# A change to a kernel

A Trainium2 kernel in raw Bass. Each change is traced through the code before it is run; then its result is given, and at the end why.

## The inputs

From the reference program:

~~~python
D_MODEL = 1024
BATCH = 1
SEQ = 256
DEPTH = 2
DEC_BATCH = 8
DEC_SEQ = 1
PAST_LEN = 1024
PAGE_SIZE = 128
N_A_LAYERS = DEPTH // 2
N_B_LAYERS = DEPTH - N_A_LAYERS
D_PLE = 256
D_FF = 2816
EPS = 1e-6
SSM_EXPAND = 2
D_INNER = SSM_EXPAND * D_MODEL
SSM_HEAD_DIM = 64
SSM_HEADS = D_INNER // SSM_HEAD_DIM
SSM_GROUPS = 8
HEADS_PER_GROUP = SSM_HEADS // SSM_GROUPS
D_STATE = 128
CONV_W = 4
CONV_DIM = D_INNER + 2 * SSM_GROUPS * D_STATE
SSD_CHUNK = 128
ATT_HEAD_DIM = 64
ATT_HEADS = D_MODEL // ATT_HEAD_DIM
ATT_KV_HEADS = 4
ATT_GROUP = ATT_HEADS // ATT_KV_HEADS
WINDOW = 128
Q_BLOCK = 128
ROPE_THETA = 10000.0
kernel_name = "yoco_mamba2_swa_sink_macaron_decoder_step"
F32 = jnp.float32
~~~

The reference program's inputs, by name, type and shape:

~~~text
x_prompt: float32 [1, 256, 1024]
x_sample: float32 [8, 1, 1024]
state_ssm: float32 [1, 8, 32, 64, 128]
state_conv: float32 [1, 8, 3, 4096]
cache_k: float32 [8, 128, 4, 64]
cache_v: float32 [8, 128, 4, 64]
p_prompt: float32 [2, 1, 256, 256]
p_sample: float32 [2, 8, 1, 256]
ffn1_norm: float32 [2, 1024]
ffn1_wi: float32 [2, 1024, 5632]
ffn1_wo: float32 [2, 2816, 1024]
mix_norm: float32 [2, 1024]
ffn2_norm: float32 [2, 1024]
ffn2_wi: float32 [2, 1024, 5632]
ffn2_wo: float32 [2, 2816, 1024]
ple_norm: float32 [2, 1024]
ple_gate: float32 [2, 1024, 1024]
ple_proj: float32 [2, 256, 1024]
ssm_in: float32 [1, 1024, 6176]
ssm_conv_w: float32 [1, 4, 4096]
ssm_conv_b: float32 [1, 4096]
ssm_dt_bias: float32 [1, 32]
ssm_a_log: float32 [1, 32]
ssm_d: float32 [1, 32]
ssm_norm: float32 [1, 2048]
ssm_out: float32 [1, 2048, 1024]
kv_norm: float32 [1024]
w_kv: float32 [1024, 512]
k_norm: float32 [64]
w_q: float32 [1, 1024, 1024]
q_norm: float32 [1, 64]
attn_sinks: float32 [1, 16]
w_o: float32 [1, 1024, 1024]
~~~

## The kernel

This version passes the check below. Parts that the changes do not touch are left out, as marked.

~~~python
from contextlib import ExitStack
import numpy as np
import concourse.bass as bass
from concourse import mybir
F32 = mybir.dt.float32
F32R = mybir.dt.float32r
ACT = mybir.ActivationFunctionType
ALU = mybir.AluOpType
AX = mybir.AxisListType
P = 128
D = 1024
KT = D // P
T = 256
SEQS = 8
N = T + SEQS
FT = 2816 // P
EPS = 1e-6
HEADS = 32
XT = 16
G = 8
CT = 32
WINDOW = 128
AH = 16
RING = 4
# ... lines 25 to 31 stand in the diff
    U0[_name] = sum(n for _, n in STAGES[:len(U0)])
A0, _a = {}, 0
for _name, _n in STAGES:
    A0[_name] = _a
    if not (_name[:3] in ("f1o", "f2o") or _name in ("sout", "o")):
        _a += 4 * _n if _name[:2] == "pp" else _n
A0["end"] = _a
BSTAGE = {"f1o0": 0, "sout": 1, "f2o0": 2, "f1o1": 3, "o": 4, "f2o1": 5}
NORM = {"f1i0": 0, "sin": 1, "f2i0": 2, "pg0": 3, "f1i1": 4, "q": 5, "f2i1": 6, "pg1": 7}
POOLED = ["f1i0", "sin", "pg0", "f1i1", "q", "f2i1", "pg1"]
XREADY = {"f1i0": 0, "sin": 8, "f2i0": 16, "pg0": 24, "f1i1": 32, "q": 40, "f2i1": 48, "pg1": 56}
HREADY = {"f1o0": 0, "sout": FT, "f2o0": FT + XT, "f1o1": 2 * FT + XT, "o": 3 * FT + XT, "f2o1": 3 * FT + XT + 8}
HEAD_TILES, HEAD_BATCH = 10, 5
# ... lines 45 to 51 left out
NV = 269 + AH
# ... lines 53 to 55 left out
SIN = [("dt", 0)] + [("z", _t) for _t in Z_FIRST]
for _g in range(G):
    SIN += [("conv", 4 * _g + _k) for _k in range(4)] + [("z", _t) for _t in Z_AFTER[_g]]
CONV_TILE = [t_ for _g in range(G) for t_ in (16 + _g, 24 + _g, 2 * _g, 2 * _g + 1)]
# ... lines 60 to 67 left out
NORM_AT = [t_ + 1 for t_ in GATE_AT]
# ... lines 69 to 76 left out
    return H0_BUF[:g + 1].count(H0_BUF[g])
def late_unit(n):
    if n < 17:
        return U0["f2i0"] + 10 + 2 * n
# ... lines 81 to 86 stand in the diff
                 y_out, ssm_p, conv_t, kv_p, ssm_s, conv_h, k_old, v_old, kv_new):
    dtx_rows = nc.dram_tensor("dtx_rows", (G, SEQS * 256), F32, kind="Internal").ap()
    stat_rows = nc.dram_tensor("stat_rows", (G, N), F32, kind="Internal").ap()
    with ExitStack() as ctx:
# ... lines 91 to 101 left out
        with nc.sbuf_tensor("under", [P, 2 * FT * N], F32) as under:
# ... lines 103 to 108 left out
        hh = sb("hh", [P, FT, N], F32R)
        hl = sb("hl", [P, FT, N], F32R)
        xact = sb("xact", [P, CT, N])
        with nc.sbuf_tensor("xh2", [P, KT, N], F32R) as xh2, nc.sbuf_tensor("xl2", [P, KT, N], F32R) as xl2:
            pass
        zs = sb("zs", [P, XT, N])
        ph = sb("ph", [P, 2, N], F32R)
        pl = sb("pl", [P, 2, N], F32R)
# ... lines 117 to 121 left out
        gsq = sb("gsq", [P, 2, N])
        small = sb("small", [P, 1024])
        bank = [ctx.enter_context(nc.psum_tensor(f"bank{b}", [P, 512], F32)) for b in range(8)]
# ... lines 125 to 131 left out
        lo_ready = sem("lo_ready")
        unit_used = sem("unit_used")
        a_free = sem("a_free")
# ... lines 135 to 148 left out
        p_landed = sem("p_landed")
        ph_ready = sem("ph_ready")
        pl_ready = sem("pl_ready")
        pj_done = sem("pj_done")
        sig_done = sem("sig_done")
        dve_step = sem("dve_step")
# ... lines 155 to 254 left out
        zf = zs[:, :, :].rearrange("p k n -> p (k n)")
        convs = zf[:, 8 * N:8 * N + 768].rearrange("p (k w s) -> p k w s", k=CT, w=3)
        dgl = xact[0:64, 15, 0:256].rearrange("p (s h) -> p s h", s=SEQS)
# ... lines 258 to 264 left out
        late = xact[:, 16:32, :].rearrange("p k n -> p (k n)")
        late_low = xact[:, 0:16, :].rearrange("p k n -> p (k n)")
# ... lines 267 to 271 left out
        guf = gu[:, :, :].rearrange("p k n -> p (k n)")
        h1, hist = guf[:, 0:256], guf[:, 256:512].rearrange("p (k s) -> p k s", k=CT)
        dsum = [guf[:, 512 + 32 * b:544 + 32 * b].rearrange("p (k s) -> p k s", k=4) for b in range(2)]
        w1 = [guf[:, 576 + 16 * b:592 + 16 * b].rearrange("p (k s) -> p k s", k=2) for b in range(2)]
# ... lines 276 to 282 stand in the diff
        kc = xf[:, 14 * N:14 * N + 2048].rearrange("p (k s w) -> p k s w", k=2, s=SEQS)
        vc = xf[:, 22 * N:22 * N + 2048].rearrange("p (s n) -> p s n", s=SEQS)
        o32 = zs[:, 0, 0:KT * SEQS].rearrange("p (k s) -> p k s", k=KT)
        zb = zs[:, 8:16, :].rearrange("p k n -> p (k n)")
# ... lines 287 to 290 left out
        nsink = small[:, 30:30 + AH]
# ... lines 292 to 294 left out
        def link(eng, step, count, ins):
            count[0] += 1
            ins.then_inc(step, 1)
            eng.wait_ge(step, count[0])
        @block.sync
        def _(sp):
# ... lines 301 to 307 left out
            with sp.Fori(1, NU // RING) as i:
                for s in range(RING):
                    sp.wait_ge(lo_ready, i * RING + (s - RING + 1))
                    sp.dma_start(raw[:, s, :], weights[bass.ds(i * RING + s, 1)].rearrange("u p n -> p (u n)")).then_inc(raw_landed[s], 16)
            for u in range(NU // RING * RING, NU):
                sp.wait_ge(lo_ready, u - RING + 1)
# ... lines 314 to 319 left out
        def _(pe):
            pe.sem_inc(unit_used, RING)
            def split_products(out, w, tile, rh, rl, start, stop):
                c = slice(tile * P, tile * P + P)
                pe.matmul(out, whi[:, w, c], rh, start=start, stop=False)
                pe.matmul(out, whi[:, w, c], rl, start=False, stop=False)
                return pe.matmul(out, wlo[:, w, c], rh, start=False, stop=stop)
            def unit_a(stage, i, j, b_wait=None, x_wait=False, rh=xh, rl=xl, kv_wait=False, banks=4):
                u, _, s = unit(U0[stage], i, j)
                out = bank[(A0[stage] + j) % banks]
                pe.wait_ge(lo_ready, u + 1)
                pe.wait_ge(a_free, A0[stage] + j + 4 * i + 5 - banks)
                if b_wait is not None:
                    pe.wait_ge(b_free, 8 * b_wait + (A0[stage] + j) % 4 + 1)
                for k in range(KT):
# ... lines 335 to 338 left out
                    mm = split_products(out[:, 0:N], s, k, rh[:, k, :], rl[:, k, :], k == 0, k == KT - 1)
                mm.then_inc(unit_used, 1)
            def sums(stage, b_wait=None):
# ... lines 342 to 350 left out
                for k in range(tiles):
                    mm = pe.matmul(bank[4][:, 0:N], ones, sq3[:, k, :], start=k == 0, stop=k == tiles - 1)
                mm.then_inc(sums_done, 1)
# ... lines 354 to 363 left out
            def head_sum_(n_):
# ... lines 365 to 367 left out
                pe.matmul(bank[5][0:20, 0:N], cs[:, C_WIN + 18 - 2 * n_:C_WIN + 38 - 2 * n_], aw[:, n_ % 2, :],
                          start=n_ in (0, HEAD_BATCH), stop=n_ in (HEAD_BATCH - 1, HEAD_TILES - 1)).then_inc(head_sum, 1)
            def head_spread(n_):
# ... lines 371 to 375 left out
                for b in range(2):
                    mm = pe.matmul(bank[6 + n_ % 2][64 * b:64 * b + 64, 0:N], ident[0:20, 2 * n_ + b:2 * n_ + b + 1].to_broadcast([20, 64]),
                                   aw[0:20, 3, :], start=True, stop=True)
                mm.then_inc(head_bc, 1)
            def head_rot(n_, tile):
                pe.wait_ge(head_n, n_ + 1)
                if n_ > 0:
                    pe.wait_ge(roped, n_)
                pe.matmul(bank[4][:, 0:N], rot, tile, start=True, stop=True).then_inc(rot_done, 1)
# ... lines 385 to 391 stand in the diff
                    hs = slice(64 * b, 64 * b + 64)
                    c_ = 8 * q + 4 * kp
                    mm = pe.matmul(bank[b][:, c_:c_ + 4], kc[hs, kp, q, :], qf[hs, 4 * kp:4 * kp + 4, T + q], start=True, stop=True)
                if q == SEQS - 1 and kp == 1:
                    mm.then_inc(dec_p, 1)
            def decode_values(q):
                if q == 0:
                    pe.wait_ge(dec_d, 4)
                for kp in range(2):
                    for b in range(2):
                        c_ = 8 * q + 4 * kp
                        mm = pe.matmul(bank[0][64 * b:64 * b + 64, c_:c_ + 4], vc[:, q, 64 * (2 * kp + b):64 * (2 * kp + b) + 64],
                                       pTd[:, 64 * b + c_:64 * b + c_ + 4], start=True, stop=True)
                if q == SEQS - 1:
                    mm.then_inc(dec_p, 1)
# ... lines 407 to 422 left out
            def ffn_in(stage, b_wait, aside=None, **ops):
                first_units(stage, 4, b_wait, **ops)
                if aside:
                    aside()
                with pe.Fori(1, 2 * FT // RING) as i:
                    for j in range(RING):
                        unit_a(stage, i, j, **ops)
            def unit_b(stage, u, s, kt, where, order, first, hready):
                pe.wait_ge(lo_ready, u + 1)
# ... lines 432 to 434 left out
                for m in order:
                    if first and m == 0:
                        pe.wait_ge(a_free, A0[where] + 4)
                    if first and m == 2 and stage == "o":
                        pe.wait_ge(hl_ready, HREADY[stage] + KT)
                    mm = split_products(bank[m][:, 0:N], s, m, rh, rl, first, False)
                mm.then_inc(unit_used, 1)
            def sout_part(j, tiles, last=False):
                pe.wait_ge(lo_ready, U0["sout"] + j + 1)
                pe.wait_ge(hl_ready, HREADY["sout"] + j + 1)
                for m in tiles:
                    mm = split_products(bank[m][:, 0:N], (U0["sout"] + j) % RING, m, hh[:, j, :], hl[:, j, :], j == 0, False)
                if last:
                    mm.then_inc(unit_used, 1)
            def stage_b(stage, n, after, begun=0):
                h0_ = HREADY[stage]
                if not begun:
                    u, _, s = unit(U0[stage], 0, 0)
# ... lines 453 to 455 left out
                with pe.Fori(0, loops) as i:
                    for j in range(begun, RING + begun):
                        u, _, s = unit(U0[stage], i, j)
                        unit_b(stage, u, s, i * RING + j, after, range(8), False, i * RING + (h0_ + j + 1))
                for j in range(begun + loops * RING, n - 2):
                    u, _, s = unit(U0[stage], 0, j)
                    unit_b(stage, u, s, j, after, range(8), False, h0_ + j + 1)
                pe.wait_ge(lo_ready, U0[stage] + n)
                pe.wait_ge(hl_ready, h0_ + n)
                for m in range(KT):
                    for j in (n - 2, n - 1):
                        mm = split_products(bank[m][:, 0:N], (U0[stage] + j) % RING, m, hh[:, j, :], hl[:, j, :], False, j == n - 1)
                    if m < KT - 1:
                        mm.then_inc(b_done, 1)
                mm.then_inc(unit_used, 2)
            def embed(stage, layer):
                pe.wait_ge(pl_ready, layer + 1)
                for j in range(2):
                    u, _, s = unit(U0[stage], 0, j)
                    pe.wait_ge(lo_ready, u + 1)
                    for m in range(4):
                        a = A0[stage] + 4 * j + m
                        pe.wait_ge(a_free, a + 1)
# ... lines 479 to 484 stand in the diff
                if c == 0:
                    pe.wait_ge(conv_act, 4 * g + 4)
                if k > 0:
                    pe.wait_ge(ssd_read, k)
                pe.matmul(bank[4][:, 0:128], xact[:, 16 + g, r], xact[:, 24 + g, r], start=True, stop=True)
                pe.transpose(bank[4][:, 128:256], xact[:, 16 + g, r], ident)
                pe.transpose(bank[4][:, 256:384], xact[:, 2 * g, r], ident)
                pe.transpose(bank[4][:, 384:512], xact[:, 2 * g + 1, r], ident).then_inc(ssd_in, 1)
# ... lines 493 to 500 left out
            def chunk_out(k):
# ... lines 502 to 514 left out
                mm = pe.matmul(bank[3][:, 0:256], cbb[k % 2][:, 128:256], xte[k % 2], start=True, stop=True)
                if c == 1:
                    mm = pe.matmul(bank[3][:, 256:512], xact[:, 24 + g, 128:256], h1, start=True, stop=True)
                mm.then_inc(ssd_part, 1)
            def add_inter(g):
                pe.wait_ge(ssd_isc, g + 1)
                for n_ in range(2):
                    mm = pe.matmul(bank[6][:, 256 * n_ + 128:256 * n_ + 256], isc[:, 128 * n_:128 * n_ + 128], ident,
                                   start=False, stop=True, skip_group_check=True)
                mm.then_inc(ssd_tr, 1)
            def decode_rows(g):
# ... lines 526 to 530 left out
                for q in range(SEQS):
                    mm = pe.matmul(bank[7][32 * (q % 4):32 * (q % 4) + 32, 256 * (q // 4):256 * (q // 4) + 256],
                                   dact[:, g, 1, q:q + 1].to_broadcast([P, 32]), h0buf[H0_BUF[g]][:, 256 * q:256 * q + 256], start=True, stop=True)
                mm.then_inc(h0_used, 1)
# ... lines 535 to 547 left out
            def norm_sums(g):
# ... lines 549 to 553 left out
                pe.matmul(rows, ones[:, 0:32], gsq[:, 0, :], start=True, stop=True).then_inc(gated_sum, 1)
            def sin_unit(j):
                u, _, s = unit(U0["sin"], 0, j)
                out = bank[sin_bank(j)]
                pe.wait_ge(lo_ready, u + 1)
                if j < 7:
                    pe.wait_ge(b_free, sin_bank(j) + 1)
                else:
                    pe.wait_ge(a_free, A0["sin"] + (j - 2 if j < 9 else j + 3))
                for k in range(KT):
                    if j == 0:
                        pe.wait_ge(xl_ready, XREADY["sin"] + k + 1)
                    mm = split_products(out[:, 0:N], s, k, xh[:, k, :], xl[:, k, :], k == 0, k == KT - 1)
                mm.then_inc(unit_used, 1)
# ... lines 568 to 573 left out
            def pre_sums():
                pe.wait_ge(pre_d, 1)
                for c in range(2):
# ... lines 577 to 579 left out
                    mm = pe.matmul(bank[2][:, 128 * c:128 * c + 128], da4[c], tri, start=True, stop=True)
                mm.then_inc(pre_p, 1)
# ... lines 582 to 617 left out
            pe.wait_ge(a_free, A0["f2i0"] + 4)
# ... lines 619 to 632 left out
            ffn_in("f2i0", 1, dtx_rows_out)
            embed("pp0", 0)
            stage_b("f2o0", FT, "pg0")
            first_units_p("pg0", 2)
            ffn_in("f1i1", None, rh=xh2, rl=xl2)
            for j in range(4):
                unit_a("kv", 0, j, kv_wait=(j == 0))
            stage_b("f1o1", FT, "q")
            for t in range(HEAD_TILES + 6):
                if t < KT:
                    unit_a("q", 0, t, 3 if t < 4 else None, x_wait=(t == 0))
                if t == 0:
                    pe.wait_ge(b_free, 8 * 4)
                    for c in range(2):
                        for n_ in range(2):
                            mm = pe.transpose(bank[7][:, 256 * c + 128 * n_:256 * c + 128 * n_ + 128], vf[:, n_, 128 * c:128 * c + 128], ident)
                    mm.then_inc(v_tr, 1)
                if t == 1:
# ... lines 651 to 656 stand in the diff
                    head_rot(t - 6, kf[:, t - 6, :] if t < 8 else qf[:, t - 8, :])
                if t in (12, 13, 14):
                    for q in range(3 * (t - 12), min(3 * (t - 11), SEQS)):
                        decode_scores(q, 0)
            def scores(e):
                t, b = e // 2, e % 2
                hs = slice(64 * b, 64 * b + 64)
                if e == 0:
                    pe.wait_ge(roped, HEAD_TILES)
# ... lines 666 to 670 left out
            def transposes(e):
# ... lines 672 to 674 left out
                for n_ in range(3):
                    mm = pe.transpose(bank[6 + e % 2][:, 128 * n_:128 * n_ + 128], sm[e % 3][:, 128 * n_:128 * n_ + 128], ident)
                mm.then_inc(p_tr, 1)
            def weighted_sum(e):
                t, b = e // 2, e % 2
# ... lines 680 to 685 stand in the diff
                pe.matmul(ob[:, 128:256], vtok[:, 0, v_], pT_[e % 2][:, 128:256], start=True, stop=False)
# ... lines 687 to 692 stand in the diff
                    transposes(e - 2)
                if 0 <= e - 3:
                    weighted_sum(e - 3)
                if e + 2 < AH:
                    scores(e + 2)
                decode_step(e)
# ... lines 699 to 705 stand in the diff
        def _(act):
            steps = [0]
            def round_unit(u, q, s):
                act.wait_ge(raw_landed[s], q * 16 + 16)
                act.wait_ge(unit_used, u + 1)
                act.activation(whi[:, s, :], raw[:, s, :], ACT.Copy).then_inc(hi_ready, 1)
            def ahead(stage, i, j):
                if U0[stage] + RING + j < NU:
                    round_unit(*unit(U0[stage] + RING, i, j))
            def late_outers(u):
                for n in range(8 * SEQS):
                    q, k = n // 8, n % 8
                    if k < 4 and late_unit(n) == u:
                        if k == 0:
                            act.wait_ge(late_b_in[q % 2], 16 * (q // 2 + 1))
                        for i in (2 * k, 2 * k + 1):
                            part = late_b(q)[:, 256 * i:256 * i + 256]
                            act.activation(part, part, ACT.Copy, scale=dact[:, q, 0, i:i + 1]).then_inc(late_outer, 1)
            def ahead_all(stage, n, late_work=False):
                n -= 2
                if late_work:
                    for j in range(n):
                        ahead(stage, 0, j)
                        late_outers(U0[stage] + j)
# ... lines 730 to 736 left out
            def high_x(m, gain, xh=xh):
                act.activation(xh[:, m, :], x[:, m, :], ACT.Copy, scale=vs[:, gain + m:gain + m + 1]).then_inc(xh_ready, 1)
# ... lines 739 to 750 left out
            def root(stage):
                act.wait_ge(sums_done, NORM[stage] + 1)
                act.activation(rstd[:, :], bank[4][:, 0:N], ACT.Sqrt, scale=1.0 / D, bias=eps).then_inc(std_ready, 1)
            def ffn_in(stage, out, ffn, aside=None, late_work=False):
                def silu(i, p):
                    act.wait_ge(a_free, A0[stage] + 4 * i + 2 * p + 1 + 4)
                    act.activation(gu[:, 2 * p, :], gu[:, 2 * p, :], ACT.Silu).then_inc(silu_done, 1)
                def round_h(i, p):
                    act.wait_ge(h_ready, FT * ffn + 2 * i + p + 1)
                    dst = hh[:, 2 * i + p, :] if isinstance(i, int) else hh[:, bass.ds(2 * i + p, 1), :].rearrange("p a n -> p (a n)")
                    act.activation(dst, gu[:, 2 * p + 1, :], ACT.Copy).then_inc(hh_ready, 1)
                ahead(stage, 0, 0)
                ahead(stage, 0, 1)
                if stage in NORM:
                    root(stage)
                act.preload_act_table(ACT.Silu)
                silu(0, 0)
                ahead(stage, 0, 2)
                round_h(0, 0)
                silu(0, 1)
                ahead(stage, 0, 3)
                round_h(0, 1)
                if aside:
                    aside()
                def body(i, at):
                    ahead(stage, i, 0)
                    silu(i, 0)
                    at(0)
                    ahead(stage, i, 1)
                    round_h(i, 0)
                    at(1)
                    ahead(stage, i, 2)
                    silu(i, 1)
                    at(2)
                    ahead(stage, i, 3)
                    round_h(i, 1)
                    at(3)
                if late_work:
                    for i in range(1, 2 * FT // RING):
                        body(i, lambda j: late_outers(U0[stage] + 4 * i + j))
                else:
                    with act.Fori(1, 2 * FT // RING) as i:
                        body(i, lambda j: None)
            def gates(gate, layer, gain):
                root(gate)
                for j in range(KT + 2):
                    if j < KT:
                        ahead(gate, 0, j)
                        act.wait_ge(a_free, A0[gate] + j + 1 + 4)
# ... lines 800 to 805 left out
            def split_p(layer):
                act.wait_ge(p_landed, 16 * (layer + 1))
                act.activation(ph[:, :, :], gsq[:, :, :], ACT.Copy).then_inc(ph_ready, 1)
            def head_square(n_, tile, a):
                act.wait_ge(a_free, a + 1 + 4)
# ... lines 811 to 815 left out
            def head_root(batch):
                act.wait_ge(head_sum, HEAD_TILES if batch else HEAD_BATCH)
# ... lines 818 to 835 left out
            act.activation(xact[:, 9, 0:66], xact[:, 9, 0:66], ACT.Exp).then_inc(dt_a_step, 1)
            act.preload_act_table(ACT.Silu)
            def tap_last(s_, c):
                act.wait_ge(a_free, A0["sin"] + s_ + 1 + 4)
                act.activation(xact[:, CONV_TILE[c], 0:T], xraw[:, c % 4, 3:3 + T], ACT.Identity,
                               scale=vs[:, V_CW + 3 * CT + c:V_CW + 3 * CT + c + 1], bias=vs[:, V_CB + c:V_CB + c + 1]).then_inc(conv_first, 1)
            def conv_silu(c):
                act.wait_ge(conv_sum, 3 * c + 3)
                act.activation(xact[:, CONV_TILE[c], 0:T], xact[:, CONV_TILE[c], 0:T], ACT.Silu).then_inc(conv_act, 1)
            def zsilu(s_, t):
                act.wait_ge(a_free, A0["sin"] + s_ + 1 + 4)
                act.activation(zs[:, t, :], zs[:, t, :], ACT.Silu).then_inc(z_silu, 1)
# ... lines 848 to 850 left out
            def select(k):
# ... lines 852 to 854 left out
                act.activation(diffLg[k % 2], diffL[c].bitcast(F32), ACT.Copy, scale=cs[:, C_SEL + g:C_SEL + g + 1]).then_inc(ssd_sel, 1)
# ... lines 856 to 862 left out
            def copy_rows(g):
# ... lines 864 to 866 left out
                act.activation(crow, bank[7][:, 0:512], ACT.Copy).then_inc(dec_copied, 1)
            def high_z(t):
                act.wait_ge(gn_ready, t + 1)
                act.activation(hh[:, t, :], zs[:, t, :], ACT.Copy).then_inc(hh_ready, 1)
            for s_ in range(SLOTS):
# ... lines 872 to 887 left out
                if s_ == PRE_AT - 1:
                    act.wait_ge(dt_d_step, DT_STEPS)
                    for q in range(4):
                        r, c = slice(32 * q, 32 * q + 32), slice(66 * q, 66 * q + 66)
                        act.activation(dd[0:32, c], xact[r, 8, 0:66], ACT.Copy)
                        ins = act.activation(dd[32:64, c], xact[r, 14, 0:66], ACT.Copy)
                    ins.then_inc(dt_a_step, 1)
                    for c in range(2):
                        act.activation(diffR[c][64:128].rearrange("p (k l) -> p k l", k=4),
                                       cs[64:128, C_IND:C_IND + 4].unsqueeze(2).to_broadcast([64, 4, P]), ACT.Copy)
                        act.activation(diffL[c][0:64], ones[0:64], ACT.Copy)
                if s_ == PRE_AT + 3:
                    act.wait_ge(pre_p, 2)
                    act.activation(cum4, bank[2][:, 0:256], ACT.Copy).then_inc(pre_a, 1)
# ... lines 902 to 910 left out
                if s_ in GATE_AT:
# ... lines 912 to 915 left out
                    act.activation(gsq[:, :, :], zs[:, 2 * g:2 * g + 2, :], ACT.Square).then_inc(gated_sq, 1)
# ... lines 917 to 936 left out
            act.dma_start(gsq[:, :, :], pT[0]).then_inc(p_landed, 16)
            def dtx_copy():
                act.wait_ge(dtx_tr, 1)
                act.activation(dtxt, bank[5][:, 0:P], ACT.Copy).then_inc(dtx_row, 1)
            ffn_in("f2i0", "f2o0", 1, lambda: [dtx_copy(), split_p(0)], late_work=True)
            for j in range(2):
                ahead("pp0", 0, j)
                late_outers(U0["pp0"] + j)
            ahead_all("f2o0", FT, late_work=True)
            split_x(G_PLE, 2, "f2o0", FT)
            gates("pg0", 0, G_F1 + 8)
            def kv_high():
                for m in range(KT):
                    act.activation(xh[:, m, :], x[:, m, :], ACT.Copy, scale=vs[:, G_KV + m:G_KV + m + 1]).then_inc(kvh_ready, 1)
            ffn_in("f1i1", "f1o1", 2, kv_high, late_work=True)
# ... lines 952 to 958 stand in the diff
                    ahead("q", 0, t)
                if t == 1:
# ... lines 961 to 967 stand in the diff
                act.activation(dm[:, 3:4], dm[:, 1:2], ACT.Exp, bias=vs[:, V_SINKD:V_SINKD + 1]).then_inc(dec_a, 1)
            for e in range(AH + 4):
                if 0 <= e - 3 < AH:
                    n_ = e - 3
# ... lines 972 to 974 left out
                    act.activation(pT_[n_ % 2], bank[6 + n_ % 2][:, 0:384], ACT.Copy).then_inc(p_read, 1)
                if e == 7:
                    decode_exp()
                if e < AH:
# ... lines 979 to 983 left out
                if e == 15:
                    act.wait_ge(dec_d, 5)
                    act.activation(hh[:, 0:KT, T:N], o32, ACT.Copy).then_inc(dec_o, 1)
                if e >= 5 and e % 2 == 1:
                    t = (e - 5) // 2
                    act.wait_ge(pv_done, 2 * t + 2)
# ... lines 990 to 999 stand in the diff
        @block.vector
        def _(dve):
            steps = [0]
            def low_unit(u, q, s):
                dve.wait_ge(hi_ready, u + 1)
                dve.tensor_tensor(wlo[:, s, :], raw[:, s, :], whi[:, s, :].bitcast(F32), ALU.subtract).then_inc(lo_ready, 1)
            def ahead(stage, i, j):
                if U0[stage] + RING + j < NU:
                    low_unit(*unit(U0[stage] + RING, i, j))
# ... lines 1009 to 1020 left out
            def add_b(stage, n, scale, gain, after):
                b = BSTAGE[stage]
                for m in range(KT):
                    if m < 7:
                        dve.wait_ge(b_done, 7 * b + m + 1)
                    else:
                        dve.wait_ge(unit_used, U0[stage] + n + RING)
# ... lines 1028 to 1034 left out
            def row_factor(stage):
                dve.wait_ge(std_ready, NORM[stage] + 1)
                link(dve, dve_step, steps, dve.reciprocal(rstd[:, :], rstd[:, :]))
            def take(dst, stage, j, i=0):
                dve.wait_ge(unit_used, U0[stage] + j + 4 * i + 1 + RING)
                src = bank[sin_bank(j) if stage == "sin" else (A0[stage] + j) % 4]
                dve.tensor_tensor(dst, src[:, 0:N], rstd[:, :], ALU.mult).then_inc(a_free, 1)
            def ffn_in(stage, out, ffn, aside=None, late_groups=0):
# ... lines 1043 to 1046 left out
                def hidden(i, p):
                    dve.wait_ge(silu_done, FT * ffn + 2 * i + p + 1)
                    dve.wait_ge(a_free, A0[stage] + 4 * i + 2 * p + 2 + 4)
# ... lines 1050 to 1087 left out
                with dve.Fori(7 if late_groups else 1, 2 * FT // RING) as i:
                    body(i)
            def embed(stage, layer):
                for j in range(2):
                    for m in range(4):
                        if m < 3:
# ... lines 1094 to 1106 stand in the diff
                    if j < KT:
                        take(gu[:, j % 4, :], gate, j)
                    if 1 <= j <= KT:
                        gated_add(j - 1)
                    if j < KT:
                        ahead(gate, 0, j)
                    if gain is not None and j >= 3:
                        low_x(j - 3, gain, XREADY["f1i1"], xh2, xl2)
# ... lines 1115 to 1118 left out
            def low_p(layer):
                dve.wait_ge(ph_ready, layer + 1)
                dve.tensor_tensor(pl[:, :, :], gsq[:, :, :], ph[:, :, :].bitcast(F32), ALU.subtract).then_inc(pl_ready, 1)
# ... lines 1122 to 1128 left out
            def rope(n_, tile):
                dve.wait_ge(rot_done, n_ + 1)
                dve.tensor_tensor(aw[:, 2, :], bank[4][:, 0:N], sinT, ALU.mult)
                link(dve, dve_step, steps, dve.tensor_tensor(tile, tile, cosT, ALU.mult))
                dve.tensor_tensor(tile, tile, aw[:, 2, :], ALU.add).then_inc(roped, 1)
            dve.sem_inc(a_free, 4)
# ... lines 1135 to 1140 left out
            ffn_in("f1i0", "f1o0", 0)
            ahead_all("f1o0", FT)
            add_b("f1o0", FT, 0.5, G_MIX, "sin")
            dve.memset(xraw[:, :, 0:3], 0.0)
            t_, e_, m_, r_, q_, s2_, a_ = (xact[:, 8 + k, 0:66] for k in range(7))
            n_dt = [0]
            def dt_step(ins):
                link(dve, dt_d_step, n_dt, ins)
            def dt_take():
                dve.wait_ge(unit_used, U0["sin"] + 1 + RING)
                for q in range(4):
                    r, c = slice(32 * q, 32 * q + 32), slice(66 * q, 66 * q + 66)
                    ins = dve.tensor_tensor(t_[r], bank[0][r, c], rstd[r, c], ALU.mult)
                ins.then_inc(a_free, 1)
                dve.wait_ge(a_free, A0["sin"] + 1 + 4)
                dt_step(dve.tensor_scalar(t_, t_, vs[:, V_DTB:V_DTB + 1], None, ALU.add))
                dt_step(dve.scalar_tensor_tensor(out=e_, in0=t_, scalar=-1.0, in1=t_, op0=ALU.mult, op1=ALU.min))
                dt_step(dve.tensor_scalar(m_, t_, 0.0, None, ALU.max))
# ... lines 1159 to 1191 left out
            def pre_tokens():
# ... lines 1193 to 1197 left out
                for k in (0, 32):
                    ins = dve.tensor_tensor(dgl[k:k + 32], ident[k:k + 32, k:k + 32].unsqueeze(1).to_broadcast([32, SEQS, HEADS]),
                                            dd[k:k + 32, T:N].unsqueeze(2).to_broadcast([32, SEQS, HEADS]), ALU.mult)
                ins.then_inc(pre_d, 1)
            def pre_sums():
# ... lines 1203 to 1210 left out
                for k in (32, 96):
                    ins = dve.tensor_tensor(cum4[k:k + 32], bank[2][k:k + 32, 0:256], cum4[k:k + 32].bitcast(F32), ALU.subtract)
# ... lines 1213 to 1272 left out
            def finish(g):
                dve.wait_ge(ssd_tr, g + 1)
                for n_ in range(2):
                    xt_ = xact[:, 2 * g + n_, 0:T]
                    ins = dve.scalar_tensor_tensor(out=xt_, in0=xt_, scalar=vs[:, V_D + 2 * g + n_:V_D + 2 * g + n_ + 1],
                                                   in1=bank[6][:, 256 * n_:256 * n_ + 256], op0=ALU.mult, op1=ALU.add)
                ins.then_inc(ssd_y, 1)
            def low_z(t):
                dve.wait_ge(hh_ready, HREADY["sout"] + t + 1)
                dve.tensor_tensor(hl[:, t, :], zs[:, t, :], hh[:, t, :].bitcast(F32), ALU.subtract).then_inc(hl_ready, 1)
            def gate(g):
# ... lines 1284 to 1286 left out
                dve.tensor_tensor(zs[:, 2 * g:2 * g + 2, :], zs[:, 2 * g:2 * g + 2, :], xact[:, 2 * g:2 * g + 2, :], ALU.mult).then_inc(gated, 1)
# ... lines 1288 to 1290 left out
            def normed(t):
                dve.scalar_tensor_tensor(out=zs[:, t, :], in0=zs[:, t, :], scalar=vs[:, V_NG + t:V_NG + t + 1],
                                         in1=xact[:, t // 2 * 2, :], op0=ALU.mult, op1=ALU.mult).then_inc(gn_ready, 1)
# ... lines 1294 to 1361 left out
            ffn_in("f2i0", "f2o0", 1, lambda: low_p(0))
            embed("pp0", 0)
            ahead_all("f2o0", FT)
            add_b("f2o0", FT, 0.5, G_PLE, "pg0")
            gates("pg0", 0, G_F1 + 8)
            ffn_in("f1i1", "f1o1", 2, lambda: [low_kv(m) for m in range(KT)], late_groups=6)
            dve.wait_ge(late_out[1], 16 * SEQS // 2)
            for j in range(4):
                take((kf if j < 2 else vf)[:, j % 2, :], "kv", j)
                ahead("kv", 0, j)
            ahead_all("f1o1", FT)
            add_b("f1o1", FT, 0.5, G_MIX + 8, "q")
            for t in range(HEAD_TILES + 6):
                if t == 1:
                    row_factor("q")
                    take(qf[:, 0, :], "q", 0)
                    take(qf[:, 1, :], "q", 1)
                    dve.wait_ge(v_tr, 1)
# ... lines 1380 to 1385 stand in the diff
                    rope(t - 6, kf[:, t - 6, :] if t < 8 else qf[:, t - 8, :])
                if t < KT:
                    ahead("q", 0, t)
                if t == HEAD_BATCH - 1:
                    head_inverse(0)
                if t == HEAD_TILES - 1:
                    head_inverse(1)
            def decode_step(n_):
# ... lines 1394 to 1400 left out
                elif n_ == 2:
                    dve.tensor_scalar(dS[:, 0:128], bank[0][:, 128:256], SCALE, None, ALU.mult)
                    dve.tensor_scalar(dS[0:64, 128:129], bank[0][0:64, 256:257], SCALE, None, ALU.mult)
                    link(dve, dve_step, steps, dve.tensor_scalar(dS[64:128, 128:129], bank[1][64:128, 256:257], SCALE, None, ALU.mult))
                    link(dve, dve_step, steps, dve.tensor_reduce(dm[:, 0:1], dS, AX.X, ALU.max))
                    link(dve, dve_step, steps, dve.tensor_scalar(dm[:, 0:1], dm[:, 0:1], vs[:, V_SINKD:V_SINKD + 1], None, ALU.max))
# ... lines 1407 to 1409 left out
                else:
                    for b in range(2):
                        hs = slice(64 * b, 64 * b + 64)
                        od3 = od[hs, :].rearrange("p (s k i) -> p s k i", s=SEQS, k=2)
                        link(dve, dve_step, steps, dve.tensor_tensor(od3, bank[1][hs, 128 + 64 * b:192 + 64 * b].rearrange("p (s k i) -> p s k i", s=SEQS, k=2),
                                                                     vf[hs, :, T:N].rearrange("p k s -> p s k").unsqueeze(3).to_broadcast([64, SEQS, 2, 4]), ALU.mult))
                        ins = dve.tensor_tensor(o32[hs].rearrange("p (k i) s -> p s k i", k=2), od3,
                                                bank[0][hs, 0:64].rearrange("p (s k i) -> p s k i", s=SEQS, k=2), ALU.add)
                    ins.then_inc(dec_d, 1)
            def decode_prob():
                dve.wait_ge(dec_a, 1)
                link(dve, dve_step, steps, dve.tensor_tensor(dm[:, 4:5], dm[:, 2:3], dm[:, 3:4], ALU.add))
                link(dve, dve_step, steps, dve.reciprocal(dm[:, 4:5], dm[:, 4:5]))
                link(dve, dve_step, steps, dve.tensor_scalar(dP, dP, dm[:, 4:5], None, ALU.mult))
                dve.tensor_scalar(dgP, ident, dP[:, 128:129], None, ALU.mult).then_inc(dec_d, 1)
            def maxima(e):
# ... lines 1426 to 1432 left out
                link(dve, dve_step, steps, dve.tensor_reduce(mx[b][:, 1:2], sm[b][:, 128:384], AX.X, ALU.max))
                dve.tensor_scalar(nmx[b], mx[b], -1.0, nsink[:, e:e + 1], ALU.mult, ALU.min).then_inc(s_max, 1)
            def probabilities(e):
                b = e % 3
                dve.wait_ge(s_exp, e + 1)
                link(dve, dve_step, steps, dve.tensor_tensor(rr[b], rs[b], es[b], ALU.add))
                link(dve, dve_step, steps, dve.reciprocal(rr[b], rr[b]))
                dve.tensor_scalar(sm[b][:, 0:128], sm[b][:, 0:128], rr[b][:, 0:1], None, ALU.mult)
                dve.tensor_scalar(sm[b][:, 128:384], sm[b][:, 128:384], rr[b][:, 1:2], None, ALU.mult).then_inc(s_prob, 1)
            link(dve, dve_step, steps, dve.tensor_scalar(nsink, vs[:, V_SINK:V_SINK + AH], -1.0, None, ALU.mult))
            for e in range(AH + 5):
                if e < AH:
# ... lines 1445 to 1450 stand in the diff
                    decode_step(2)
                if e == 8:
                    decode_prob()
                if e == 9:
# ... lines 1455 to 1459 left out
                    dve.tensor_tensor(hl[:, 0:KT, T:N], o32, hh[:, 0:KT, T:N].bitcast(F32), ALU.subtract).then_inc(dec_l, 1)
                if e >= 6 and e % 2 == 0:
                    t = (e - 6) // 2
                    dve.wait_ge(hh_ready, HREADY["o"] + t + 1)
# ... lines 1464 to 1471 stand in the diff
        @block.gpsimd
        def _(pool):
            steps = [0]
# ... lines 1475 to 1492 left out
            link(pool, pool_step, steps, pool.tensor_tensor(hist, convs[:, :, 0, :], taps(0, 0, G), ALU.mult))
            link(pool, pool_step, steps, pool.tensor_tensor(hist, hist, vs[:, V_CB:V_CB + CT].unsqueeze(2).to_broadcast([P, CT, SEQS]), ALU.add))
            for k in (1, 2):
                link(pool, pool_step, steps, pool.tensor_tensor(hwork, convs[:, :, k, :], taps(k, 0, G), ALU.mult))
                ins = pool.tensor_tensor(hist, hist, hwork, ALU.add)
                if k == 1:
                    link(pool, pool_step, steps, ins)
            ins.then_inc(hist_ready, 1)
            pool.wait_ge(hist_ready, 1)
            def tail_copy(s_, c):
                pool.wait_ge(a_free, A0["sin"] + s_ + 1 + 4)
                pool.tensor_copy(tailraw[:, c, :], xraw[:, c % 4, T:T + 3 + SEQS]).then_inc(tail_copied, 1)
            def dec_conv(g):
# ... lines 1506 to 1508 left out
                link(pool, pool_step, steps, pool.tensor_tensor(dsum[g % 2], tailraw[:, 4 * g:4 * g + 4, 3:3 + SEQS], taps(3, g, g + 1), ALU.mult))
# ... lines 1510 to 1518 left out
            def dec_outputs(g):
                tiles = slice(2 * g, 2 * g + 2)
                pool.wait_ge(dec_read, g + 1)
                link(pool, pool_step, steps, pool.tensor_tensor(t1d[:, tiles, :], t1d[:, tiles, :], w1[g % 2], ALU.add))
                pool.tensor_tensor(xact[:, tiles, T:N], t1d[:, tiles, :], w2[g % 2], ALU.add).then_inc(dec_y, 1)
            def pair_squares(g):
                pool.wait_ge(gated_sq, g + 1)
                pool.tensor_tensor(gsq[:, 0, :], gsq[:, 0, :], gsq[:, 1, :], ALU.add).then_inc(gated_pair, 1)
# ... lines 1527 to 1529 left out
            def stats_in(b):
                pool.wait_ge(stat_out, 16 * (b + 1))
                pool.dma_start(xact[:, 8 * b:8 * b + 8:2, :], stat_rows[4 * b:4 * b + 4, :].unsqueeze(0).to_broadcast([P, 4, N])).then_inc(stat_in, 16)
# ... lines 1533 to 1564 left out
            def late_load(q):
# ... lines 1566 to 1568 left out
                if q == 5:
                    pool.wait_ge(unit_used, U0["pg0"] + RING)
                pool.dma_start(late_b(q), dtx_rows[q:q + 1, :].to_broadcast([P, SEQS * 256])).then_inc(late_b_in[q % 2], 16)
            def late_piece(n):
# ... lines 1573 to 1575 left out
                pool.wait_ge(unit_used, late_unit(n) + RING)
# ... lines 1577 to 1612 left out
            add_squares("f2i1")
            add_squares("pg1")
# ... lines 1615 to 1619 left out
def in_a(w):
    m = w.shape[1] // P
    return w.reshape(KT, P, m, P).transpose(2, 1, 0, 3).reshape(m, P, UNIT)
def ffn_units(wi):
    return in_a(wi).reshape(2, FT, P, UNIT).transpose(1, 0, 2, 3).reshape(2 * FT, P, UNIT)
def in_b(w):
    return w.reshape(-1, P, UNIT)
def proj_units(w):
    return w.reshape(2, P, 2, 4, P).transpose(2, 1, 3, 0, 4).reshape(2, P, UNIT)
def columns(v):
    return v.reshape(-1, P).T
# ... lines 1631 to 1652 left out
def kernel(**inputs):
# ... lines 1654 to 1656 left out
    perm = [(2 * (t // 4) + b) * 4 + t % 4 for t in range(KT) for b in range(2)]
    ssm_in = a["ssm_in"][0]
    conv_units, z_units = in_a(ssm_in[:, 2048:6144]), in_a(ssm_in[:, 0:2048])
    weights = np.concatenate([
        ffn_units(a["ffn1_wi"][0]), in_b(a["ffn1_wo"][0]),
        in_a(np.tile(ssm_in[:, 6144:6176], (1, 4))), *[(conv_units[CONV_TILE[i]] if kind == "conv" else z_units[i])[None] for kind, i in SIN[1:]],
# ... lines 1663 to 1670 stand in the diff
    fm = lambda r: r.T.reshape(-1, P, r.shape[0]).transpose(1, 0, 2)
    xT = fm(rows(a["x_prompt"][0], a["x_sample"][:, 0]))
    pT = np.stack([fm(rows(a["p_prompt"][l, 0], a["p_sample"][l, :, 0])) for l in range(2)])
    v = [columns(a[n][l]) for n in ("ffn1_norm", "mix_norm", "ffn2_norm", "ple_norm") for l in range(2)] + [columns(a["kv_norm"])]
# ... lines 1675 to 1680 left out
    v += [np.broadcast_to(sinks[perm][None, :], (P, AH))]
    vec = np.concatenate(v, axis=1)
    assert vec.shape == (P, NV)
    convst = a["state_conv"][0].reshape(SEQS, 3, CT, P).transpose(3, 2, 1, 0)[:, CONV_TILE]
    ssm0 = a["state_ssm"][0].reshape(SEQS, G, 4, 64, P).transpose(1, 4, 0, 2, 3).reshape(G, P, SEQS * 256)
    ck = a["cache_k"].reshape(SEQS, WINDOW, 256)
    cv = a["cache_v"].reshape(SEQS, WINDOW, 256)
    kcT = a["cache_k"].reshape(SEQS, WINDOW, 2, 2, 64).transpose(3, 4, 2, 0, 1).reshape(P, 2, SEQS, WINDOW)
    vcT = cv.transpose(1, 0, 2)
    nc = bacc.Bacc("TRN2", target_bir_lowering=False, num_devices=1)
    arrays = {"weights": weights, "xT": xT, "pT": pT, "cst": constants(), "vec": vec, "convst": convst, "ssm0": ssm0,
              "kcT": kcT, "vcT": vcT, "ck": ck, "cv": cv}
    arrays = {k: np.ascontiguousarray(v_) for k, v_ in arrays.items()}
    ins = {k: nc.dram_tensor(k, v_.shape, mybir.dt.from_np(v_.dtype), kind="ExternalInput").ap() for k, v_ in arrays.items()}
# ... lines 1695 to 1698 left out
    trunk_kernel(nc, i["weights"], i["xT"], i["pT"], i["cst"], i["vec"], i["convst"], i["ssm0"], i["kcT"], i["vcT"],
# ... lines 1700 to 1702 left out
    y = o["y"].transpose(2, 1, 0).reshape(N, D)
    ssm_p = o["ssm_p"].reshape(P, HEADS, 64).transpose(1, 2, 0)[None, None]
    place = np.argsort(CONV_TILE)
    conv_t, conv_h = o["conv_t"][:, place], o["conv_h"][:, place]
    conv_p = conv_t[:, :, 0:3].transpose(2, 1, 0).reshape(1, 1, 3, CT * P)
    heads = lambda t: t.reshape(2, 64, 2, -1).transpose(3, 2, 0, 1).reshape(-1, 4, 64)
    k_p, v_p = heads(o["kv_p"][0])[None], heads(o["kv_p"][1])[None]
    ssm_s = o["ssm_s"].reshape(G, P, SEQS, 4, 64).transpose(2, 0, 3, 4, 1).reshape(1, SEQS, HEADS, 64, P)
    conv_s = np.concatenate([conv_h, conv_t[:, :, None, 3:]], axis=2).transpose(3, 2, 1, 0).reshape(1, SEQS, 3, CT * P)
    k_s, v_s = (np.concatenate([o[n].reshape(SEQS, WINDOW - 1, 4, 64), heads(o["kv_new"][j])[:, None]], axis=1)
                for j, n in enumerate(("k_old", "v_old")))
    return (y[None, :T], y[T:][:, None], ssm_p, conv_p, k_p, v_p, ssm_s, conv_s, k_s, v_s)
~~~

## The check

Each version is built for the chip and then run in the instruction-level simulator with its race detector on. The run must end, and the outputs must be finite and agree with the reference within bounds. A version can fail by a data race, a semaphore race, a deadlock, NaN or inf, wrong values, a read of memory that it has not written, or a refusal by the build. The simulator fills memory that was never written with NaN and refuses most reads of bytes that still belong to an earlier tile.

## Change 1, to the kernel above

~~~diff
--- before.py
+++ after.py
@@ -25,7 +25,7 @@
 UNIT = KT * P
 SCALE = 64 ** -0.5
 STAGES = [("f1i0", 2 * FT), ("f1o0", FT), ("sin", 49), ("sout", XT), ("f2i0", 2 * FT), ("pp0", 2), ("f2o0", FT), ("pg0", 8),
-          ("f1i1", 2 * FT), ("kv", 4), ("f1o1", FT), ("q", 8), ("o", 8), ("f2i1", 2 * FT), ("pp1", 2), ("f2o1", FT), ("pg1", 8)]
+          ("f1i1", 2 * FT), ("kv", 4), ("f1o1", FT), ("q", 8), ("pp1", 2), ("o", 8), ("f2i1", 2 * FT), ("f2o1", FT), ("pg1", 8)]
 NU = sum(n for _, n in STAGES)
 U0 = {}
 for _name, _n in STAGES:
@@ -81,6 +81,10 @@
     if n < 40:
         return U0["pp0"] + n - 17
     return U0["f1i1"] + 4 + 5 * (n - 40) // 3
+EMBED_AT = {8: (0,), 9: (1,), 10: (2, 3), 11: (4,)}
+EMBED_LAST = (5, 6, 7)
+def embed_bank(n):
+    return n if n < 4 else 2 + n % 2
 def unit(base, i, j):
     return base + j + 4 * i, (base + j) // RING + i, (base + j) % RING
 def trunk_kernel(nc, weights, xT, pT, cst, vec, convst, ssm0, kcT, vc_in, ck, cv,
@@ -276,7 +280,7 @@
         w2 = [guf[:, 608 + 16 * b:624 + 16 * b].rearrange("p (k s) -> p k s", k=2) for b in range(2)]
         hwork = guf[:, 512:768].rearrange("p (k s) -> p k s", k=CT)
         st = guf[:, 768:768 + N]
-        pj = xact[:, 0:8, :]
+        pj = [[xact[:, j, :] for j in range(8)], [zs[:, 1 + j, :] for j in range(7)] + [xact[:, 30, :]]]
         qf, kf, vf = xact[:, 0:8, :], xact[:, 8:10, :], xact[:, 10:12, :]
         xf = xact[:, :, :].rearrange("p k n -> p (k n)")
         vtok = xf[:, 12 * N:12 * N + 512].rearrange("p (c n) -> p c n", c=2)
@@ -385,7 +389,7 @@
             def decode_scores(q, kp):
                 if q == 0 and kp == 0:
                     pe.wait_ge(cache_in, 32)
-                    pe.wait_ge(a_free, A0["q"] + KT + 4)
+                    pe.wait_ge(a_free, A0["pp1"] + 2 + 4)
                 if q == 0:
                     pe.wait_ge(roped, 6 if kp == 0 else HEAD_TILES)
                 for b in range(2):
@@ -479,6 +483,14 @@
                         for k in range(2):
                             mm = split_products(bank[a % 4][:, 0:N], s, 2 * m + k, ph[:, k, :], pl[:, k, :], k == 0, k == 1)
                         mm.then_inc(unit_used if m == 3 else pj_done, 1)
+            def embed_piece(n):
+                j, m = n // 4, n % 4
+                pe.wait_ge(pl_ready, 2)
+                pe.wait_ge(lo_ready, U0["pp1"] + j + 1)
+                pe.wait_ge(a_free, A0["pp1"] + (n + 1 if n < 4 else n + 3))
+                for k in range(2):
+                    mm = split_products(bank[embed_bank(n)][:, 0:N], (U0["pp1"] + j) % RING, 2 * m + k, ph[:, k, :], pl[:, k, :], k == 0, k == 1)
+                mm.then_inc(unit_used if m == 3 else pj_done, 1)
             def chunk_in(k):
                 g, c = k // 2, k % 2
                 r = slice(128 * c, 128 * c + 128)
@@ -651,6 +663,8 @@
                     sums("q", 3)
                 if t < HEAD_TILES:
                     head_sum_(t)
+                for n_ in EMBED_AT.get(t, ()):
+                    embed_piece(n_)
                 if 0 <= t - 5 < HEAD_TILES:
                     head_spread(t - 5)
                 if 0 <= t - 6:
@@ -680,6 +694,8 @@
                 pe.wait_ge(p_read, e + 1)
                 if t >= 2 and b == 0:
                     pe.wait_ge(hl_ready, HREADY["o"] + t - 1)
+                if t < 2 and b == 0:
+                    pe.wait_ge(a_free, A0["f2i1"] + 4)
                 ob = bank[2 + t % 2][64 * b:64 * b + 64, :]
                 v_ = slice(64 * (2 * (t // 4) + b), 64 * (2 * (t // 4) + b) + 64)
                 pe.matmul(ob[:, 0:128], vtok[:, 0, v_], pT_[e % 2][:, 0:128], start=True, stop=True)
@@ -687,6 +703,8 @@
                 pe.matmul(ob[:, 128:256], vtok[:, 1, v_], pT_[e % 2][:, 256:384], start=False, stop=True).then_inc(pv_done, 1)
             scores(0)
             scores(1)
+            for n_ in EMBED_LAST:
+                embed_piece(n_)
             pe.wait_ge(v_tok, 1)
             for e in range(AH + 3):
                 if 0 <= e - 2 < AH:
@@ -699,7 +717,6 @@
             pe.wait_ge(dec_l, 1)
             stage_b("o", 8, "f2i1")
             ffn_in("f2i1", 4)
-            embed("pp1", 1)
             stage_b("f2o1", FT, "pg1")
             first_units_p("pg1", 5)
         @block.scalar
@@ -952,7 +969,19 @@
             for j in range(4):
                 ahead("kv", 0, j)
             ahead_all("f1o1", FT)
+            act.dma_start(gsq[:, :, :], pT[1]).then_inc(p_landed, 16)
             split_x(G_MIX + 8, 3, "f1o1", FT)
+            def embed_copy(n):
+                j, m = n // 4, n % 4
+                if n == 0:
+                    act.wait_ge(a_free, A0["pp1"] + 4)
+                if m < 3:
+                    act.wait_ge(pj_done, 3 * (2 + j) + m + 1)
+                else:
+                    act.wait_ge(unit_used, U0["pp1"] + j + 1 + RING)
+                act.activation(pj[1][n], bank[embed_bank(n)][:, 0:N], ACT.Copy).then_inc(a_free, 1)
+                if m == 3:
+                    ahead("pp1", 0, j)
             for t in range(HEAD_TILES):
                 head_square(t, kf[:, t, :] if t < 2 else qf[:, t - 2, :], A0["kv"] + t if t < 2 else A0["q"] + t - 2)
                 if t < KT:
@@ -961,7 +990,17 @@
                     root("q")
                 if t == HEAD_BATCH - 1:
                     head_root(0)
+                if t == 2:
+                    split_p(1)
+                if t < HEAD_TILES - 1:
+                    for n_ in EMBED_AT.get(t, ()):
+                        embed_copy(n_)
             head_root(1)
+            for t in range(HEAD_TILES - 1, HEAD_TILES + 6):
+                for n_ in EMBED_AT.get(t, ()):
+                    embed_copy(n_)
+            for n_ in EMBED_LAST:
+                embed_copy(n_)
             def decode_exp():
                 act.wait_ge(dec_a_go, 1)
                 act.activation(dP, dS, ACT.Exp, bias=dm[:, 1:2], accum_out=dm[:, 2:3])
@@ -990,10 +1029,7 @@
                     act.activation(hh[:, t, 0:T], bank[2 + t % 2][:, 0:T], ACT.Copy).then_inc(hh_ready, 1)
             ahead_all("o", 8)
             split_x(G_F2 + 8, 4, "o", 8)
-            act.dma_start(gsq[:, :, :], pT[1]).then_inc(p_landed, 16)
-            ffn_in("f2i1", "f2o1", 3, lambda: split_p(1))
-            ahead("pp1", 0, 0)
-            ahead("pp1", 0, 1)
+            ffn_in("f2i1", "f2o1", 3)
             ahead_all("f2o1", FT)
             split_x(G_PLE + 8, 5, "f2o1", FT)
             gates("pg1", 1, None)
@@ -1094,13 +1130,13 @@
                             dve.wait_ge(pj_done, 3 * (2 * layer + j) + m + 1)
                         else:
                             dve.wait_ge(unit_used, U0[stage] + j + 1 + RING)
-                        dve.tensor_copy(pj[:, 4 * j + m, :], bank[(A0[stage] + 4 * j + m) % 4][:, 0:N]).then_inc(a_free, 1)
+                        dve.tensor_copy(pj[layer][4 * j + m], bank[(A0[stage] + 4 * j + m) % 4][:, 0:N]).then_inc(a_free, 1)
                     ahead(stage, 0, j)
             def gates(gate, layer, gain):
                 def gated_add(j):
                     t_ = gu[:, j % 4, :]
                     dve.wait_ge(sig_done, KT * layer + j + 1)
-                    link(dve, dve_step, steps, dve.tensor_tensor(t_, t_, pj[:, j, :], ALU.mult))
+                    link(dve, dve_step, steps, dve.tensor_tensor(t_, t_, pj[layer][j], ALU.mult))
                     dve.tensor_tensor(x[:, j, :], x[:, j, :], t_, ALU.add).then_inc(x_final, 1)
                 row_factor(gate)
                 for j in range(KT + 3):
@@ -1380,6 +1416,11 @@
                     dve.tensor_copy(vtok, bank[7][:, :].rearrange("p (c n) -> p c n", c=2)).then_inc(v_tok, 1)
                 if 2 <= t < KT:
                     take(qf[:, t, :], "q", t)
+                if t == 3:
+                    low_p(1)
+                for n_ in EMBED_AT.get(t - 1, ()):
+                    if n_ % 4 == 3:
+                        ahead("pp1", 0, n_ // 4)
                 if 0 <= t - 5 < HEAD_TILES:
                     head_norm(t - 5, kf[:, t - 5, :] if t < 7 else qf[:, t - 7, :], V_KN if t < 7 else V_QN)
                 if 0 <= t - 6:
@@ -1445,6 +1486,8 @@
                     maxima(e)
                 if 0 <= e - 1 < AH:
                     probabilities(e - 1)
+                if e == 2:
+                    ahead("pp1", 0, 1)
                 if e == 4:
                     decode_step(1)
                 if e == 6:
@@ -1464,8 +1507,7 @@
                     dve.tensor_tensor(hl[:, t, 0:T], bank[2 + t % 2][:, 0:T], hh[:, t, 0:T].bitcast(F32), ALU.subtract).then_inc(hl_ready, 1)
             ahead_all("o", 8)
             add_b("o", 8, 1.0, G_F2 + 8, "f2i1")
-            ffn_in("f2i1", "f2o1", 3, lambda: low_p(1))
-            embed("pp1", 1)
+            ffn_in("f2i1", "f2o1", 3)
             ahead_all("f2o1", FT)
             add_b("f2o1", FT, 0.5, G_PLE + 8, "pg1")
             gates("pg1", 1, None)
@@ -1663,8 +1705,8 @@
         in_b(a["ssm_out"][0]),
         ffn_units(a["ffn2_wi"][0]), proj_units(a["ple_proj"][0]), in_b(a["ffn2_wo"][0]), in_a(a["ple_gate"][0]),
         ffn_units(a["ffn1_wi"][1]), in_a(a["w_kv"]), in_b(a["ffn1_wo"][1]),
-        in_a(a["w_q"][0].reshape(D, AH, 64)[:, perm].reshape(D, D)), in_b(a["w_o"][0].reshape(AH, 64, D)[perm].reshape(D, D)),
-        ffn_units(a["ffn2_wi"][1]), proj_units(a["ple_proj"][1]), in_b(a["ffn2_wo"][1]), in_a(a["ple_gate"][1]),
+        in_a(a["w_q"][0].reshape(D, AH, 64)[:, perm].reshape(D, D)), proj_units(a["ple_proj"][1]), in_b(a["w_o"][0].reshape(AH, 64, D)[perm].reshape(D, D)),
+        ffn_units(a["ffn2_wi"][1]), in_b(a["ffn2_wo"][1]), in_a(a["ple_gate"][1]),
     ])
     assert weights.shape == (NU, P, UNIT)
     rows = lambda p, s: np.concatenate([p, s])
~~~

### Trace

1. Hunks in order.
 - `STAGES`: pp1 (2 units) moves ahead of o. `U0`/`A0` shift.
 - `EMBED_AT`, `EMBED_LAST`, `embed_bank`: eight pieces n=0..7 on banks 0,1,2,3,2,3,2,3.
 - `pj`: a list per layer; layer 1 in zs rows 1..7 and xact row 30.
 - `decode_scores`: the a_free threshold moves to `A0["pp1"] + 2 + 4`.
 - `embed_piece`: new PE matmuls; waits on pl_ready, lo_ready, a_free; increments pj_done or unit_used.
 - PE q loop: pieces at t=8..11, between `head_sum_` and `head_spread`; pieces 5..7 after `scores(1)`.
 - `weighted_sum`: new a_free wait for t<2. `embed("pp1", 1)` is removed on PE and DVE.
 - ACT: the pT[1] DMA into gsq and `split_p(1)` come earlier; `embed_copy` replaces the DVE copies and increments a_free.
 - DVE: `low_p(1)` at t=3; `ahead("pp1", …)` at t=11 and e=2; `pj[layer][j]` in `gates`.
 - Host weights: ple_proj[1] goes before w_o.

2. Numbers. `U0`: q 277, pp1 285, o 287, f2i1 295, f2o1 339, pg1 361, NU 369. `A0`: kv 197, q 201, pp1 209, f2i1 217, pg1 261. The weights list follows the same order, so unit 285 holds ple_proj[1] and 287 starts w_o. f2i1 keeps residue 1 mod 4, as before (209 then, 217 now). Host layout agrees with `U0`.

3. Meaning of a_free. DVE begins with `dve.sem_inc(a_free, 4)`. After the take of q unit j, its value is 4+201+j+1 = 206+j. Take 0 gives 206, take 4 gives 210, take 7 gives 213. The old decode wait, `A0["q"] + KT + 4`, was 213, which agrees.

4. Mixed increments of a_free. DVE and ACT both raise it now. `embed_copy(0)` waits `A0["pp1"] + 4` = 213, so ACT adds nothing until all DVE takes of q are counted. The eight copies reach 221. DVE f2i1 takes need unit_used from stage f2i1, and PE gets there only past `weighted_sum`, which waits `A0["f2i1"] + 4` = 221. The two sources stay apart.

5. Bank reuse of the later pieces. n=4 (bank 2) waits 209+7 = 216: three copies, 0..2, done, so bank 2 is read. n=5 (bank 3) waits 217: copy 3 done. n=6 waits 218: copy 4. n=7 waits 219: copy 5. Each threshold is exact.

6. Bank reuse of the first pieces. `unit_a` uses `bank[(A0[stage] + j) % banks]`: q j=0..7 go to banks 1,2,3,0,1,2,3,0. The last users are therefore j=4 on bank 1, j=5 on bank 2, j=6 on bank 3 and j=7 on bank 0. Those takes give 210, 211, 212 and 213. `embed_piece` waits `n + 1` past 209: n=0 waits 210, n=1 211, n=2 212, n=3 213. Pieces 1, 2 and 3 are covered. Piece 0 writes bank 0 after only take 4, though bank 0 needs take 7 (213). The removed `embed` wrote bank `a % 4`, for which a+1 was right; `embed_bank(0)` is 0, while 209 % 4 is 1.

7. Does something else on PE at t=8 imply take 7? The order there is `unit_a("q",0,7)` at t=7 (writes bank 0), `head_sum_(7)`, `head_spread(2)`, `head_rot(1)`, then at t=8 `head_sum_(8)`, `embed_piece(0)`.
 - `lo_ready` ≥ 286 is met by unit 285, which DVE does in `ahead("q", 0, 4)`, at t=4.
 - `pl_ready` ≥ 2 comes from `low_p(1)` at t=3.
 - `head_sum_(8)` consumes ACT's `head_square(8, qf[:, 6, :], A0["q"] + 6)`, which waits a_free ≥ 207+1+4 = 212: take 6 only. Take 7 is tied to square 9, summed at t=9.
 - ACT's preceding `ahead("q", 0, 7)` rounds unit 288 and waits unit_used 289, meaning PE has finished unit 284. It says the bank was written, not that DVE read it.
 - `head_rot(1)` waits head_n ≥ 2 and roped ≥ 1. DVE does `head_norm(1)` and `rope(0)` at t=6, before its take at t=7.
 - The waits of `head_spread` and `head_sum_` are partly left out. Nothing printed makes them depend on DVE's t=7 work.

8. Can PE really get there first? DVE after `rope(0)` still has `ahead("q", 0, 6)`, a 1024-column subtract gated by hi_ready, and only then `take(qf[:, 7, :], "q", 7)`, reading bank 0. PE needs only rope(0), square 8 and the old thresholds. So the `start=True` matmul of piece 0 into bank 0 is unordered against the DVE read of q tile 7. The Trainium skill's PSUM page says the chip does not arbitrate two engines on one bank and quadrant, and that colliding reads mostly return wrong data. ACT's later 213 wait in `embed_copy(0)` comes behind the matmul and cannot hold it back.

9. Remaining places, deadlock. `embed_copy(0)` on ACT follows `head_square(8)` and needs piece 0, which PE issues after `head_sum_(8)`: no cycle. Piece 1 at t=9 follows `head_sum_(9)`, fed by square 9, which ACT does before its copy 1. Copy 3 then `ahead("pp1", 0, 0)` rounds unit 289, needing unit_used 290, met by piece 3 at t=10. DVE asks for it at t=11. Unit 290 waits for piece 7, which follows `scores(1)`, whose inputs need only rope; DVE's request at e=2 closes that loop forward.

10. Remaining places, decode banks. Decode scores write banks 0 and 1 from t=12; `A0["pp1"] + 2 + 4` = 215 means copies 0 and 1 are done. `weighted_sum` on banks 2 and 3 waits 221 at its first even heads, so all copies are out.

11. Remaining places, storage. zs rows 1..7 lie between `o32` in row 0 and `zb` from row 8. `vc` ends at 22·264+2048 = 7856, below row 30 at 7920. Other aliases on lines 287 to 290 are not printed. ACT may read PSUM and write SBUF, so `embed_copy` is legal. The gsq load precedes `split_p(1)`, which waits p_landed 32.

12. Weighing. The one fault found is certain as missing order: piece 0 waits 210 where bank 0 needs 213, and the race is met at t=8, ahead of anything decoded. Overwritten values in q tile 7 would be a later symptom. The forecast is a data race on PSUM bank 0; the residual doubt is a hidden wait in the omitted lines of the head functions.

Verdict before the run: it fails with a data race (chance of passing: 14 in 100).

### Result

The version failed with a data race.

~~~text
PsumBankConflict: PSUM bank conflict (core 0): PE WRITE(bank0) and the earlier DVE READ(bank0) both use PSUM bank 0, partitions 0-31, and nothing orders them: the earlier instruction is DVE instruction #1060 and engine PE is only synchronized with DVE instructions through #1058.
Prior Instruction I-9757 : DVE TensorTensor wait:S[unit_used]>=289 out=[dt.float32@xact_set+1848:[[8448, 128], [1, 264]]] in=[dt.float32@bank0_set:[[512, 128], [1, 264]], dt.float32@rstd_set:[[264, 128], [1, 264]]] op=AluOpType.mult  update:S[a_free]++1
Current Instruction I-4678 :  PE Matmult wait:S[a_free]>=210 out=[dt.float32@bank0_set:[[512, 128], [1, 264]]] in=[dt.float32r@ph_set:[[528, 128], [1, 264]], dt.float32r@whi_set+1024:[[4096, 128], [1, 128]]] start_tensor_calc=True stop_tensor_calc=False tile_size=(128, 128) tile_position=(0, 0) 
~~~

## Trying a fix

Step 6 found it. The PE matmul waiting `a_free` >= 210 is `embed_piece(0)`; the DVE read at `unit_used` >= 289, output offset 1848 = 7·264, is q take 7. Bank 0 needs 213. Changing the new wait supplies it and keeps the bank plan that `decode_scores` counts on.

~~~diff
--- before.py
+++ after.py
@@ -488,5 +488,5 @@
                 pe.wait_ge(pl_ready, 2)
                 pe.wait_ge(lo_ready, U0["pp1"] + j + 1)
-                pe.wait_ge(a_free, A0["pp1"] + (n + 1 if n < 4 else n + 3))
+                pe.wait_ge(a_free, A0["pp1"] + (4 if n < 4 else n + 3))
                 for k in range(2):
                     mm = split_products(bank[embed_bank(n)][:, 0:N], (U0["pp1"] + j) % RING, 2 * m + k, ph[:, k, :], pl[:, k, :], k == 0, k == 1)
~~~

Piece 0 now waits for 213, so take 7 has read bank 0; pieces 1 to 3 need no more. Take 7 depends only on PE work up to t=7, and square 9 needs the same take, so no cycle is visible. The later thresholds 216 to 219 stay exact. What remains is a second fault hidden by the first, most likely an alias of zs rows 1 to 7 or xact row 30 on the left-out lines. Chance of passing: 73 in 100.

The patched version passed the check.

The run confirms that a wait for 213 before piece 0 closes the reported race, and that no further fault shows in the simulator; the patched version was not run on a chip. The patch cures the fault. It gives up starting piece 0 before take 7 has read bank 0. Raising the count for `n == 0` alone would do as well, since pieces 1 to 3 follow piece 0 on PE.

## Why change 1 failed

The rule comes from the Trainium skill's PSUM page: the chip does not arbitrate, and a TensorE write overlapping a VectorE read on one bank and quadrant raises an error and mostly corrupts the read. Before the change, `embed` paired the wait for a + 1 with `bank[a % 4]`, and `decode_scores` waited for all eight q takes before it wrote bank 0.

The trace in hindsight. The verdict was right. Steps 6 to 8 decided it, and they hold. Step 7 rested partly on left-out lines of `head_sum_` and `head_spread` and said so; the result settles that doubt, since it reports that nothing orders the pair. The later-bank thresholds of step 5 and the decode wait of step 10 stand unchanged in the patched version. The unprinted aliases doubted in step 11 drew no objection in its simulator run.

To carry over. When new matmuls reuse rotating PSUM banks behind a counted semaphore, compute for each one which bank it writes and which count releases that bank's last reader. A threshold that follows the stage offset modulo 4 is right for every piece only if the bank choice uses the same offset.
